# A change to a kernel

A Trainium2 kernel in raw Bass for eight cores. Each change is traced through the code before it is run; then its result is given, and at the end why.

## The inputs

From the reference program:

~~~python
D_MODEL = 2048
BATCH = 32
SEQ = 256
DEPTH = 2
DEC_BATCH = 2
DEC_SEQ = 1024
GRID_W = 64
D_MIX = D_MODEL
D_A = D_MIX // 2
D_B = D_MIX // 4
D_C = D_MIX - D_A - D_B
LRU_BLOCKS = 8
LRU_BW = D_A // LRU_BLOCKS
LRU_C = 8.0
CONV_A_W = 4
FNET_GROUPS = 4
FNET_GW = D_B // FNET_GROUPS
CONV_C_W = 31
D_IN = 2 * D_A + D_B + 2 * D_C
D_FF = ((8 * D_MODEL + 3 * 256 - 1) // (3 * 256)) * 256
N_MOD = 6
EPS = 1e-6
def setup_inputs(seed: int = 0) -> dict:
    key = jax.random.key(seed)
    ks = jax.random.split(key, 32)
    f32 = jnp.float32
    def nrm(k, shape, scale):
        return jax.random.normal(k, shape, f32) * scale
    a0 = jax.random.uniform(ks[12], (DEPTH, 2, D_A), f32, minval=0.9, maxval=0.999)
    return {
        "x_prompt": nrm(ks[0], (BATCH, SEQ, D_MODEL), 1.0),
        "x_sample": nrm(ks[1], (DEC_BATCH, DEC_SEQ, D_MODEL), 1.0),
        "c": nrm(ks[2], (DEC_BATCH, D_MODEL), 1.0),
        "state_lru": nrm(ks[3], (DEC_BATCH, DEPTH, 2, D_A), 1.0),
        "c_ctx": nrm(ks[4], (D_MODEL,), 1.0),
        "w_mod": nrm(ks[5], (DEPTH, D_MODEL, N_MOD * D_MODEL), 0.5 * D_MODEL ** -0.5),
        "b_mod": nrm(ks[6], (DEPTH, N_MOD * D_MODEL), 0.02),
        "norm_mix": 1.0 + nrm(ks[7], (DEPTH, D_MODEL), 0.02),
        "norm_ffn": 1.0 + nrm(ks[8], (DEPTH, D_MODEL), 0.02),
        "w_in": nrm(ks[9], (DEPTH, D_MODEL, D_IN), D_MODEL ** -0.5),
        "conv_a_w": nrm(ks[10], (DEPTH, CONV_A_W, D_A), CONV_A_W ** -0.5),
        "conv_a_b": nrm(ks[11], (DEPTH, D_A), 0.02),
        "lru_wa": nrm(ks[13], (DEPTH, 2, LRU_BLOCKS, LRU_BW, LRU_BW), LRU_BW ** -0.5),
        "lru_ba": nrm(ks[14], (DEPTH, 2, D_A), 0.02),
        "lru_wx": nrm(ks[15], (DEPTH, 2, LRU_BLOCKS, LRU_BW, LRU_BW), LRU_BW ** -0.5),
        "lru_bx": nrm(ks[16], (DEPTH, 2, D_A), 0.02),
        "lru_lam": jnp.log(a0) - jnp.log1p(-a0),
        "conv_c_w": nrm(ks[17], (DEPTH, CONV_C_W, D_C), CONV_C_W ** -0.5),
        "conv_c_b": nrm(ks[18], (DEPTH, D_C), 0.02),
        "ln_c_g": 1.0 + nrm(ks[19], (DEPTH, D_C), 0.02),
        "ln_c_b": nrm(ks[20], (DEPTH, D_C), 0.02),
        "out_norm": 1.0 + nrm(ks[21], (DEPTH, D_MIX), 0.02),
        "w_out": nrm(ks[22], (DEPTH, D_MIX, D_MODEL), D_MIX ** -0.5),
        "w_gu": nrm(ks[23], (DEPTH, D_MODEL, 2 * D_FF), D_MODEL ** -0.5),
        "w_down": nrm(ks[24], (DEPTH, D_FF, D_MODEL), D_FF ** -0.5),
        "final_norm": 1.0 + nrm(ks[25], (D_MODEL,), 0.02),
    }
~~~

## The kernel

This version passes the check below. Parts that the changes do not touch are left out, as marked.

~~~python
import math
from contextlib import ExitStack
import numpy as np
import concourse.bass as bass
import concourse.mybir as mybir
from concourse.bass_utils import run_bass_kernel_spmd
F32 = mybir.dt.float32
BF16 = mybir.dt.bfloat16
AF = mybir.ActivationFunctionType
ALU = mybir.AluOpType
D = 2048
NT = 1280
SEG = 256
NSEG = 5
L = 2
D_A, D_B, D_C = 1024, 512, 512
# ... lines 17 to 20 left out
CH = [(0, 512), (512, 512), (1024, 256)]
CHSEG = [(0, 2), (2, 2), (4, 1)]
CJ = [0, 0, 1]
BLK = 4096
XW, MW = 21790, 10240
FTO = [0, 1, 2, 3, 4, 5, 6, 7, 8, 9, 13, 14, 15, 10, 11, 12]
# ... lines 27 to 36 left out
NPV = _o
# ... lines 38 to 113 left out
def ffn_of(b):
    if b[0] == "mod":
        return 0 if b[1] or b[2] >= 40 else None
# ... lines 117 to 138 stand in the diff
class Signals:
    def __init__(self, nc, es, counts):
        self.of = {n: Sig(es.enter_context(nc.semaphore("s_" + n)), counts.setdefault(n, {})) for n in SIGNALS}
    def __getitem__(self, n):
        return self.of[n]
def build_once(counts):
# ... lines 145 to 148 left out
    main = {b: i for i, b in enumerate(b for b in blocks if b[0] != "P")}
    nmain = len(main)
    dr = {}
    dr["xT"] = nc.dram_tensor("xT", [128, 16, NT], F32, kind="ExternalInput").ap()
    dr["post"] = nc.dram_tensor("post", [128, 640], F32, kind="ExternalInput").ap()
    dr["cv"] = nc.dram_tensor("cv", [128, 32], F32, kind="ExternalInput").ap()
    dr["h0"] = nc.dram_tensor("h0", [128, L * 2 * 8 * NSEG], F32, kind="ExternalInput").ap()
    dr["mask"] = nc.dram_tensor("mask", [128, 4], F32, kind="ExternalInput").ap()
# ... lines 157 to 162 stand in the diff
    dr["st"] = nc.dram_tensor("st", [128, L * 2 * 8 * NSEG], F32, kind="ExternalOutput").ap()
    dr["xs"] = nc.dram_tensor("xs", [128, 16, NT], F32).ap()
    with ExitStack() as es:
        def sb(name, shape, dt):
            return es.enter_context(nc.sbuf_tensor("sb_" + name, shape, dt))
        xr = sb("x", [128, XW], F32)
        hbr = sb("hb", [128, 10240], F32)
        mr = sb("m", [128, MW], F32)
        wr = sb("wr", [128, 3, BLK], BF16)
        pv = sb("pv", [128, NPV], F32)
        modv = sb("modv", [128, L, 96, 2], F32)
        Amod = sb("Amod", [128, L, 2, 16, 2], F32)
# ... lines 175 to 179 left out
        stout = sb("stout", [128, L * 2 * 8 * NSEG], F32)
        maskt = sb("maskt", [128, 4], F32)
        cst = sb("cst", [128, 4], F32)
        ones = sb("ones", [128, 128], BF16)
        dsm = sb("dsm", [128, 1280], BF16)
# ... lines 185 to 190 stand in the diff
        def f32(reg, off, *shape):
            ap = reg[:, off:off + int(np.prod(shape))]
            return ap.rearrange("p (a b) -> p a b", a=shape[0], b=shape[1]) if len(shape) == 2 else ap
        def b16(reg, off, *shape):
            n = int(np.prod(shape))
# ... lines 196 to 202 left out
        post = f32(xr, 21150, 640)
        hb = b16(hbr, 0, 16, NT)
# ... lines 205 to 216 left out
        sq2 = b16(xr, 5120, 2, NT)
        vcs = [f32(xr, 13455, NT), f32(xr, 14735, NT), f32(hbr, 2560, NT), f32(hbr, 3840, NT)]
        T1 = f32(xr, 18590, NT)
        var, mean = f32(hbr, 0, NT), f32(hbr, 1280, NT)
        vpads = [b16(mr, 7680, NSEG, 286), b16(mr, 8395, NSEG, 286)]
        mA, mB, mC = b16(mr, 0, 8, NT), b16(mr, 5120, 4, NT), b16(mr, 7680, 4, NT)
# ... lines 223 to 230 stand in the diff
            return pv[:, PV_OFF[(name, l)]:PV_OFF[(name, l)] + n]
        def modc(l, i, kt, j):
            return modv[:, l, i * 16 + kt, j:j + 1]
# ... lines 234 to 262 left out
        bank_of = {}
        @block.sync
        def _(sp):
# ... lines 266 to 270 left out
            sp.dma_start(out=h0t[:], in_=dr["h0"]).then_inc(*S["h0"].inc(by=16))
            sp.dma_start(out=maskt[:], in_=dr["mask"]).then_inc(*S["mk"].inc(by=16))
            for l in range(L):
                src = dr["xT"] if l == 0 else dr["xs"]
                sp.wait_ge(*S["mA"].at(l, 7))
                if l:
# ... lines 277 to 283 stand in the diff
                    sp.dma_start(out=x[:, kt, :], in_=src[:, kt, :]).then_inc(*S["xin%d" % kt].inc(1 + l, by=16))
                sp.wait_ge(*S["mC"].at(l, 1))
                for kt in (10, 11, 12):
                    sp.dma_start(out=x[:, kt, :], in_=src[:, kt, :]).then_inc(*S["xin%d" % kt].inc(1 + l, by=16))
                for c, (t0, W) in enumerate(CH):
                    for kt in range(16):
# ... lines 290 to 293 left out
                        else:
                            sp.wait_ge(*S["fin"].at(kt, c))
                            sp.dma_start(out=dr["yT"][:, kt, t0:t0 + W],
                                         in_=x[:, kt, t0:t0 + W]).then_inc(*S["yout"].inc(kt, c, by=16))
            sp.wait_ge(*S["st"].at(L - 1, 7, 1))
            sp.dma_start(out=dr["st"], in_=stout[:]).then_inc(*S["yout"].inc("st", by=16))
            sp.wait_ge(*S["yout"].at("st"))
# ... lines 301 to 306 stand in the diff
                    l, n = b[1], b[2]
                    if l or n >= 2:
                        pn = 8 * l + n - 2
                        pool.wait_ge(*S["gate"].at(pn // 8, pn % 8, 5, 1))
                    pool.dma_start(out=lruwb[:, n % 2, :],
                                   in_=dr["lruw"][l * 8 + n]).then_inc(*S["lw%d" % (n % 2)].inc(l, n, by=16))
# ... lines 313 to 319 left out
                src = dr["pstr"][b[2]] if b[0] == "P" else dr["ws"][main[b]]
                pool.dma_start(out=wblk(b, n // 128 if n % 512 else 8),
                               in_=src[:, 0:n].rearrange("p (a b) -> p a b", a=n // 128 if n % 512 else 8,
# ... lines 323 to 329 stand in the diff
                ring_at[ring] = i + 1
                bk = RINGS[ring][i % len(RINGS[ring])]
                if owner[bk] is not None:
                    pe.wait_ge(*owner[bk])
                owner[bk] = release
                bank_of[key] = bk
                return bk
            def group(bank, W, pairs, col=0):
                out = ps[:, bank, col:col + W]
                for i, (lt, rh) in enumerate(pairs):
                    ins = pe.matmul(out, lt, rh, start=(i == 0), stop=(i == len(pairs) - 1))
# ... lines 341 to 343 left out
            def mods(l, *at):
                for ml, b in mods_after(l, at):
# ... lines 346 to 353 left out
                    if (ml, b) == (1, 0):
                        pe.wait_ge(*S["modv"].at(0, 3, 1))
                    for tl in range(2):
# ... lines 357 to 380 stand in the diff
                pe.wait_ge(*landed(b))
                for c, (t0, W) in enumerate(CH):
                    if n == 0:
                        pe.wait_ge(*S["hb"].at(l, 0, c, 15))
                    bk = take("main", ("xa", l, n, c), S["xpad"].at(l, n, c))
                    dense(bk, W, t0, bv, 0, hb, 16).then_inc(*S["xa"].inc(l, n, c))
# ... lines 387 to 406 left out
                            bk = take("main", ("y", l, tile, s), S["ycp"].at(l, tile, s))
# ... lines 408 to 414 left out
                    bk = take("main", ("inb", l, tile, c), S["xbt"].at(l, tile, c))
# ... lines 416 to 424 left out
                    bk = take("main", ("p1", l, h, tile), S["mB"].at(l, h, tile))
# ... lines 426 to 467 left out
            def conv_c(l, j):
# ... lines 469 to 471 left out
                pe.wait_ge(*S["vph"].at(l, j, 1))
                for c, (t0, W) in enumerate(CH):
                    g0, ng = CHSEG[c]
                    bk = take("four", ("cc", l, j, c), S["vc"].at(l, j, c))
                    group(bk, W, [(bv[:, t, :], vpads[j % 2][:, g0:g0 + ng, t:t + 256])
# ... lines 477 to 482 stand in the diff
                mods(l, "C", 0)
                conv_c(l, 0)
                in_c(l, 2)
                mods(l, "C", 1)
                conv_c(l, 1)
                in_c(l, 3)
                mods(l, "C", 2)
# ... lines 490 to 507 stand in the diff
                    t0, W = CH[c]
                    b = ("out1", l, q)
                    bv = wblk(b, 12)
                    if i == 0:
                        pe.wait_ge(*S["msc"].at(l, "B", 3))
                        pe.wait_ge(*S["msc"].at(l, "A", 7))
                    if i % 6 == 0:
                        pe.wait_ge(*landed(b))
                    bk = take("four", ("op", l, i), S["xup"].at(l, "out1", i))
                    col = fl * 128
# ... lines 518 to 529 stand in the diff
                bvs = [wblk((kind, l, r), 4) for r in range(2)]
                if kind == "outC":
                    pe.wait_ge(*S["msc"].at(l, "C", 3))
                for c, (t0, W) in enumerate(CH):
                    for ft in range(16):
                        if c == 0 and ft % 8 == 0:
                            pe.wait_ge(*landed((kind, l, ft // 8)))
                        if kind == "down5" and ft == 0:
                            pe.wait_ge(*S["actb"].at(l, NHT - 1, c))
                        bk = take("four", ("tp", l, kind, c, ft), S["xup"].at(l, kind, c, ft))
                        dense(bk, W, t0, bvs[ft // 8], 128 * (ft % 8), rhs, 4).then_inc(*S["tp"].inc(l, kind, c, ft))
# ... lines 541 to 548 stand in the diff
                    for tl in range(nk):
                        t = q * 8 + tl
# ... lines 551 to 563 left out
                    for i in range(48):
# ... lines 565 to 571 left out
                        bk = take("seven", ("dn", l, q, i), S["xup"].at(l, ("F", q), i))
                        dense(bk, W, t0, wblk(b, 8), 128 * fl, actb, nk).then_inc(*S["dn"].inc(l, q, i))
            pe.wait_ge(*S["init"].at())
# ... lines 575 to 580 stand in the diff
                stage_ab(l)
                stage_c(l)
                stage_out(l)
                tail_pass(l, "outC", mC, ("nf", l))
# ... lines 585 to 587 left out
        def _(act):
            def square(tag, i, c, k, src):
                W = CH[c][1]
                act.activation(out=sqb[:, k % 2, 0:W], in_=src, func=AF.Square, scale=1.0).then_inc(*S["sq"].inc(tag, i, c))
            def norm_square(tag, c, i):
                t0, W = CH[c]
                if c or i >= 2:
                    pk = 16 * c + i - 2
# ... lines 596 to 612 stand in the diff
                               scale=-1.0).then_inc(*S["lrup"].inc(l, 0))
                act.wait_ge(*S["lrup"].at(l, 0))
                act.activation(out=lrup[:, l, 2, :], in_=lrup[:, l, 2, :], func=AF.Ln, scale=1.0,
                               bias=cst[:, 1:2]).then_inc(*S["lrup"].inc(l, 1))
# ... lines 617 to 689 left out
            def glu_gate(l, j, c):
# ... lines 691 to 694 left out
                act.activation(out=T1[:, t0:t0 + W], in_=ps[:, bank_of[("incv", l, j, c, 1)], 0:W], func=AF.Tanh,
                               scale=0.5).then_inc(*S["tg"].inc(l, j, c))
            def conv_out(l, j, c):
                t0, W = CH[c]
                act.wait_ge(*S["cc"].at(l, j, c))
                act.activation(out=vcs[j][:, t0:t0 + W], in_=ps[:, bank_of[("cc", l, j, c)], 0:W], func=AF.Identity,
                               scale=0.5, bias=pvc("ccb", l, j)).then_inc(*S["vc"].inc(l, j, c))
# ... lines 702 to 710 stand in the diff
                               scale=1.0).then_inc(*S["sq"].inc(tag, i))
            def stage_c(l):
# ... lines 713 to 720 left out
                group_square(l, "B", 0)
                group_square(l, "B", 1)
                glu_gate(l, 2, 0)
                group_square(l, "B", 2)
# ... lines 725 to 777 stand in the diff
                        act.wait_ge(*S["xup"].at(l, kind, c, i))
                        norm_square(tag, c, i)
                    root(tag, c, 16)
                    if c and to is not None:
# ... lines 782 to 810 left out
            for l in range(L):
                stage_ab(l)
                stage_c(l)
                stage_out(l)
                tail_pass(l, "outC", ("nf", l), (l, 1))
                ffn(l)
# ... lines 817 to 826 stand in the diff
                dve.wait_ge(*S["mod"].at(l, {0: 31, 2: 63, 1: 79, 3: 95}[part] if l == 0 else 95))
                for j in range(2):
                    dve.tensor_tensor(out=modv[:, l, f0:f1, j], in0=pm[:, f0:f1, j],
                                      in1=pv[:, PV_OFF[("bmod", l)] + f0:PV_OFF[("bmod", l)] + f1],
# ... lines 831 to 847 left out
            def add_pos(kt, at):
# ... lines 849 to 851 left out
                else:
                    tb = post[:, 128 + (kt - 8) * 64:192 + (kt - 8) * 64].unsqueeze(1).to_broadcast([128, 16, 64])
                dve.wait_ge(*S["xin%d" % kt].at(at))
                dve.tensor_tensor(out=xv, in0=xv, in1=tb, op=ALU.add).then_inc(*S["xpos"].inc(at, kt))
            def norm(l, which, c):
# ... lines 857 to 870 stand in the diff
                dve.scalar_tensor_tensor(out=MG[g][:, i, :], in0=MG[g][:, i, :], scalar=pvc("on", l, g0 + i),
                                         in1=rstd[:, :], op0=ALU.mult, op1=ALU.mult).then_inc(*S["msc"].inc(l, g, i))
            def update(bank, gate, l, ft, c, key):
                t0, W = CH[c]
                dve.scalar_tensor_tensor(out=x[:, ft, t0:t0 + W], in0=ps[:, bank, 0:W], scalar=modc(l, gate, ft, CJ[c]),
                                         in1=x[:, ft, t0:t0 + W], op0=ALU.mult, op1=ALU.add).then_inc(*S["xup"].inc(l, *key))
# ... lines 877 to 967 left out
            def stage_c(l):
                for i in range(2):
                    dve.memset(vpads[i][:, :, 0:15], 0.0).then_inc(*S["vph"].inc(l, 4, 2 * i))
                    dve.memset(vpads[i][:, :, 271:286], 0.0).then_inc(*S["vph"].inc(l, 4, 2 * i + 1))
                dve.wait_ge(*S["vph"].at(l, 4, 3))
                glu(l, 0)
                glu(l, 1)
# ... lines 975 to 1015 stand in the diff
                for i in range(48):
                    ft, c = FTO[i // 3], i % 3
                    if c == 0:
                        if l or ft == 4 or ft > 6:
                            if l == 0:
                                add_pos(ft, 1)
                            else:
                                dve.wait_ge(*S["xin%d" % ft].at(2))
                        if l == 0:
# ... lines 1025 to 1060 stand in the diff
                    for tl in range(nk):
                        t = q * 8 + tl
                        if l == 0 and t == 4:
# ... lines 1064 to 1079 left out
                    for i in range(48):
                        ft, c = i // 3, i % 3
                        dve.wait_ge(*S["dn"].at(l, q, i))
                        update(bank_of[("dn", l, q, i)], 5, l, ft, c, (("F", q), i))
            dve.memset(cst[:, 0:1], EPS)
# ... lines 1085 to 1090 stand in the diff
                                     op1=ALU.mult).then_inc(*S["scv"].inc(1))
            dve.wait_ge(*S["scv"].at(1))
            dve.tensor_scalar(out=scv[:], in0=cvth[:], scalar1=0.5, scalar2=None,
                              op0=ALU.mult).then_inc(*S["scv"].inc(2))
            dve.wait_ge(*S["post"].at())
            for kt in range(16):
                add_pos(kt, 0)
            dve.wait_ge(*S["pv"].at())
            dve.wait_ge(*S["h0"].at())
            dve.wait_ge(*S["mk"].at())
# ... lines 1101 to 1108 stand in the diff
            for l in range(L):
                stage_ab(l)
                stage_c(l)
                stage_out(l)
# ... lines 1113 to 1119 left out
    counts = {}
# ... lines 1121 to 1127 left out
    col = (t % 64).astype(np.float32)
    nf = D // 4
# ... lines 1130 to 1132 left out
        return np.concatenate([np.sin(ang), np.cos(ang)], axis=-1)
    return np.concatenate([enc(r), enc(col)], axis=-1).astype(np.float32)
# ... lines 1135 to 1138 left out
    return np.ascontiguousarray(np.concatenate([by_row, by_col], axis=1))
# ... lines 1140 to 1165 left out
    dsm = np.zeros((128, 1280), np.float32)
# ... lines 1167 to 1172 left out
def prepare_inputs(x_prompt, x_sample, c, state_lru, c_ctx, w_mod, b_mod, norm_mix, norm_ffn, w_in,
# ... lines 1174 to 1185 left out
    pv = np.zeros((128, NPV), f32)
# ... lines 1187 to 1204 left out
    main = [b for b, begins, _ in plan() if begins and b[0] != "P"]
    ws = np.zeros((len(main), 128, BLK), f32)
    for i, b in enumerate(main):
        kind = b[0]
# ... lines 1209 to 1249 left out
    lruw = np.zeros((L * 8, 128, 512), f32)
# ... lines 1251 to 1253 left out
    p_full, p_blk, dsm = _dft_mats()
    post = _pos_table()
    pos_zero = np.zeros_like(post)
    in_maps = []
    for core in range(8):
# ... lines 1259 to 1265 left out
        cv = np.stack([_fm(cv0, 16), _fm(c_ctx, 16)], axis=-1).reshape(128, 32)
        h0 = np.zeros((128, L, 2, 8, NSEG), f32)
        if core < 2:
            for l in range(L):
                h0[:, l, 0, :, 0] = _fm(state_lru[core, l, 0], 8)
                h0[:, l, 1, :, 3] = _fm(state_lru[core, l, 1], 8)
        mask = np.zeros((128, 4), f32)
        mask[:, 0:3] = 1.0 if core < 2 else 0.0
# ... lines 1274 to 1280 stand in the diff
    f32 = np.float32
    in_maps = prepare_inputs(**inputs)
    if "nc" not in _CACHE:
# ... lines 1284 to 1292 left out
    for core in range(8):
# ... lines 1294 to 1307 left out
~~~

## The check

Each version is built for the chip and then run in the instruction-level simulator with its race detector on. The run must end, and the outputs must be finite and agree with the reference within bounds. A version can fail by a data race, a semaphore race, a deadlock, NaN or inf, wrong values, a read of memory that it has not written, or a refusal by the build. The simulator fills memory that was never written with NaN and refuses most reads of bytes that still belong to an earlier tile.

## Change 1, to the kernel above

~~~diff
--- before.py
+++ after.py
@@ -117,22 +117,22 @@
     return b[1] if b[0] in ("gu", "down", "down5") else None
 class Sig:
     def __init__(self, sem, counts):
-        self.sem, self.counts, self.n = sem, counts, 0
+        self.sem, self.counts, self.n, self.known = sem, counts, 0, bool(counts)
     def inc(self, *key, by=1):
         self.n += by
         self.counts[key] = self.n
         return self.sem, by
     def at(self, *key):
-        return self.sem, self.counts.get(key, 1)
+        return self.sem, self.counts[key] if self.known else self.counts.get(key, 1)
 SIGNALS = [
-    "pv", "cv", "h0", "mk", "dsm", "post", *("xin%d" % i for i in range(16)), *("w%d" % i for i in range(5)),
+    "pv", "cv", "h0", "mk", "dsm", "id", "post", *("xin%d" % i for i in range(16)), *("w%d" % i for i in range(5)),
     "lw0", "lw1", "yout", "xst",
     "init", "scv", "mod", "modv", "amod", "lrup", "lrupd", "scth", "xpos",
-    "sq", "cs", "rsq", "rst", "nmt", "hb",
+    "sq", "cs", "rsq", "rec", "dgr", "bc", "rst", "nmt", "hb",
     "xa", "xpad", "ph", "conv", "xcb", "gate", "th", "ex", "as2", "sqr", "ya", "gel", "u", "fix", "scan", "st",
     "hsum", "mA",
     "inb", "xbt", "y", "ycp", "p1", "mB",
-    "incv", "tg", "glu", "vph", "cc", "vc", "vcb", "vs", "lnm", "lnq", "lnv", "lsq", "lrs", "ln", "mC",
+    "incv", "tg", "glu", "vph", "cc", "vc", "vcb", "vs", "lnm", "lnq", "lnv", "ln", "mC",
     "msc", "op", "tp", "xup",
     "gu", "sil", "actb", "dn", "fin",
 ]
@@ -157,6 +157,7 @@
     dr["pv"] = nc.dram_tensor("pv", [128, NPV], F32, kind="ExternalInput").ap()
     dr["ws"] = nc.dram_tensor("ws", [nmain, 128, BLK], F32, kind="ExternalInput").ap()
     dr["pstr"] = nc.dram_tensor("pstr", [4, 128, BLK], F32, kind="ExternalInput").ap()
+    dr["id"] = nc.dram_tensor("id", [128, 128], F32, kind="ExternalInput").ap()
     dr["dsm"] = nc.dram_tensor("dsm", [128, 1280], F32, kind="ExternalInput").ap()
     dr["lruw"] = nc.dram_tensor("lruw", [L * 8, 128, 512], F32, kind="ExternalInput").ap()
     dr["yT"] = nc.dram_tensor("yT", [128, 16, NT], F32, kind="ExternalOutput").ap()
@@ -185,6 +186,9 @@
         lruwb = sb("lruwb", [128, 2, 512], BF16)
         sqb = sb("sqb", [128, 2, 512], BF16)
         rstd = sb("rstd", [128, NT], F32)
+        ident = sb("ident", [128, 128], BF16)
+        onesf = sb("onesf", [128, 128], F32)
+        rt = sb("rt", [128, 4, 10], F32)
         ps = es.enter_context(nc.psum_tensor("ps", [128, 8, 512], F32))
         S = Signals(nc, es, counts)
         block = es.enter_context(nc.Block())
@@ -223,8 +227,9 @@
         MG = {"A": mA, "B": mB, "C": mC}
         GROUPS = {"A": (8, 0), "B": (4, 8), "C": (4, 12)}
         actb = b16(mr, 0, 8, NT)
-        tmpf = f32(mr, 5120, 2, 512)
-        th = tmpf
+        th = f32(mr, 5120, 2, 512)
+        tmps = [f32(mr, 5120, 512), f32(mr, 5632, 512), rstd[:, 0:512], rstd[:, 512:1024]]
+        dg = f32(xr, 20480, 512)
         def pvc(name, l, col):
             return pv[:, PV_OFF[(name, l)] + col:PV_OFF[(name, l)] + col + 1]
         def pvs(name, l, n):
@@ -277,7 +282,7 @@
                     sp.wait_ge(*S["xst"].at(15, 2))
                 for kt in (0, 1, 2, 3, 5, 6, 7, 8, 9):
                     sp.dma_start(out=x[:, kt, :], in_=src[:, kt, :]).then_inc(*S["xin%d" % kt].inc(1 + l, by=16))
-                sp.wait_ge(*S["cs"].at(("A", l), 7, 2))
+                sp.wait_ge(*S["cs"].at(("A", l), 7))
                 sp.dma_start(out=x[:, 4, :], in_=src[:, 4, :]).then_inc(*S["xin4"].inc(1 + l, by=16))
                 sp.wait_ge(*S["glu"].at(l, 3, 2))
                 for kt in (13, 14, 15):
@@ -301,6 +306,7 @@
         @block.gpsimd
         def _(pool):
             held, inm = {}, set()
+            pool.dma_start(out=ident[:], in_=dr["id"]).then_inc(*S["id"].inc(by=16))
             pool.dma_start(out=dsm[:], in_=dr["dsm"]).then_inc(*S["dsm"].inc(by=16))
             for b in blocks:
                 if b[0] == "inA":
@@ -323,7 +329,7 @@
                                                          b=128 if n % 512 else n // 8)).then_inc(*S["w%d" % s].inc(*b, by=16))
         @block.tensor
         def _(pe):
-            RINGS = {"main": [0, 1, 2], "gate": [3, 4, 5, 6], "four": [0, 1, 2, 3], "acc": [4, 5, 6],
+            RINGS = {"main": [0, 1, 2], "gate": [3, 4, 5, 6], "four": [0, 1, 2, 3], "b4": [4], "b5": [5], "b6": [6],
                      "seven": [0, 1, 2, 3, 4, 5, 6]}
             def take(ring, key, release):
                 i = ring_at.get(ring, 0)
@@ -357,24 +363,51 @@
                         ft = 2 * b + tl
                         group(7, 2, [(bv[:, kt, tl * 128:(tl + 1) * 128], scv[:, kt * 2:kt * 2 + 2])
                                      for kt in range(16)], col=2 * ft).then_inc(*S["mod"].inc(ml, ft))
-            def colsum1(tag, i, n, c, W, src, first=None):
+            def tok_sums(bk, col, src, first, last):
+                nb = src.shape[1] // 128
+                for i in range(nb):
+                    ins = pe.matmul(ps[:, bk, col + 2 * i:col + 2 * i + 2], src[:, i * 128:(i + 1) * 128], ones[:, 0:2],
+                                    start=first and i == 0, stop=last and i == nb - 1)
+                return ins
+            def norm_sums(tag, c, i):
+                W = CH[c][1]
                 if i == 0:
-                    take("acc", (tag, c), S["rsq"].at(tag, c))
+                    last = ("nm", "nf").index(tag[0]) if tag[0] != "fn" else None
+                    take(("b4", "b5", "b6")[c], (tag, c),
+                         S["fin"].at(15, c) if last is None else S["nmt"].at(tag[1], last, c, 15))
                 pe.wait_ge(*S["sq"].at(tag, i, c))
-                pe.matmul(ps[:, bank_of[(tag, c)], 0:W], ones[:], src, start=(i == 0),
-                          stop=(i == n - 1)).then_inc(*S["cs"].inc(tag, i, c))
-            def norm_sums(tag, c, i):
-                t0, W = CH[c]
-                colsum1(tag, i, 16, c, W, sqb[:, i % 2, 0:W])
+                tok_sums(bank_of[(tag, c)], 0, sqb[:, i % 2, 0:W], i == 0, i == 15).then_inc(*S["cs"].inc(tag, i, c))
+            def spread(tag, c, bk):
+                W = CH[c][1]
+                pe.wait_ge(*S["dgr"].at(tag, c))
+                pe.matmul(ps[:, bk, 0:W], onesf[:], dg[:, 0:W], start=True, stop=True).then_inc(*S["bc"].inc(tag, c))
+            def norm_spread(tag, c):
+                spread(tag, c, bank_of[(tag, c)])
+            def group_spread(tag, c):
+                spread(tag, c, take("b6", ("bc", tag, c), S["rst"].at(tag, c)))
             def group_sums(l, g, i):
                 tag, nt = (g, l), GROUPS[g][0]
-                for c, (t0, W) in enumerate(CH):
-                    if i == 0:
-                        take("acc", (tag, c), S["rsq"].at(tag, c))
-                    if c == 0:
-                        pe.wait_ge(*S["sq"].at(tag, i))
-                    pe.matmul(ps[:, bank_of[(tag, c)], 0:W], ones[:], sq2[:, i % 2, t0:t0 + W], start=(i == 0),
-                              stop=(i == nt - 1)).then_inc(*S["cs"].inc(tag, i, c))
+                if i == 0:
+                    take("b4" if g == "B" else "b5", tag, S["rsq"].at(tag))
+                pe.wait_ge(*S["sq"].at(tag, i))
+                tok_sums(bank_of[tag], 0, sq2[:, i % 2, :], i == 0, i == nt - 1).then_inc(*S["cs"].inc(tag, i))
+            def ln_sums(l, j, c):
+                t0, W = CH[c]
+                if j == 0 and c == 0:
+                    take("b4", ("ln", l), S["lnv"].at(l))
+                bk = bank_of[("ln", l)]
+                pe.wait_ge(*S["vcb"].at(l, j, c))
+                tok_sums(bk, t0 // 64, sqb[:, 0, 0:W], j == 0 and c == 0, False)
+                pe.wait_ge(*S["sq"].at(("L", l), j, c))
+                tok_sums(bk, 20 + t0 // 64, sqb[:, 1, 0:W], False, j == 3 and c == 2).then_inc(*S["vs"].inc(l, j, c))
+            def c_sums(l, j, c):
+                t0, W = CH[c]
+                tag = ("C", l)
+                if j == 0 and c == 0:
+                    take("b5", tag, S["rsq"].at(tag))
+                pe.wait_ge(*S["sq"].at(tag, j, c))
+                tok_sums(bank_of[tag], t0 // 64, sqb[:, (3 * j + c) % 2, 0:W], j == 0 and c == 0,
+                         j == 3 and c == 2).then_inc(*S["cs"].inc(tag, j, c))
             def xa(l, n):
                 b = ("inA", l, n)
                 bv = wblk(b, 16)
@@ -477,6 +510,12 @@
                                   for t in range(31)]).then_inc(*S["cc"].inc(l, j, c))
                     if j == 1:
                         group_sums(l, "A", c)
+                        group_spread(("B", l), c)
+                    if j == 2:
+                        ln_sums(l, 0, c)
+                        group_spread(("A", l), c)
+                    if j == 3:
+                        ln_sums(l, 1, c)
             def stage_c(l):
                 in_c(l, 0)
                 in_c(l, 1)
@@ -490,18 +529,6 @@
                 conv_c(l, 2)
                 conv_c(l, 3)
                 mods(l, "C", 3)
-            def ln_sums(l, k):
-                c, j = k // 4, k % 4
-                t0, W = CH[c]
-                if j == 0:
-                    take("acc", ("lns", l, c), S["lnm"].at(l, c))
-                    take("acc", ("lnq", l, c), S["lnv"].at(l, c))
-                pe.wait_ge(*S["vcb"].at(l, c, j))
-                pe.matmul(ps[:, bank_of[("lns", l, c)], 0:W], ones[:], sqb[:, 0, 0:W], start=(j == 0),
-                          stop=(j == 3)).then_inc(*S["vs"].inc(l, c, j, 0))
-                pe.wait_ge(*S["sq"].at(("L", l), j, c))
-                pe.matmul(ps[:, bank_of[("lnq", l, c)], 0:W], ones[:], sqb[:, 1, 0:W], start=(j == 0),
-                          stop=(j == 3)).then_inc(*S["vs"].inc(l, c, j, 1))
             def stage_out(l):
                 for i in range(48):
                     q, fl, c = i // 6, i // 3 % 2, i % 3
@@ -518,12 +545,14 @@
                     pairs = [(bv[:, kt, col:col + 128], mA[:, kt, t0:t0 + W]) for kt in range(8)]
                     pairs += [(bv[:, 8 + kt, col:col + 128], mB[:, kt, t0:t0 + W]) for kt in range(4)]
                     group(bk, W, pairs).then_inc(*S["op"].inc(l, i))
-                    if 1 <= i <= 12:
-                        ln_sums(l, i - 1)
-                    if 26 <= i <= 37:
-                        k = i - 26
-                        t0, W = CH[k % 3]
-                        colsum1(("C", l), k // 3, 4, k % 3, W, sqb[:, k % 2, 0:W])
+                    if 1 <= i <= 6:
+                        ln_sums(l, 2 + (i - 1) // 3, (i - 1) % 3)
+                    if 11 <= i <= 16:
+                        group_spread((("mean", "lrs")[(i - 11) // 3], l), (i - 11) % 3)
+                    if 22 <= i <= 33:
+                        c_sums(l, (i - 22) // 3, (i - 22) % 3)
+                    if 38 <= i <= 40:
+                        group_spread(("C", l), i - 38)
                     if i % 6 == 5:
                         mods(l, "out1", q)
             def tail_pass(l, kind, rhs, tag):
@@ -541,8 +570,11 @@
                         if c or ft >= 3:
                             k = 16 * c + ft - 3
                             norm_sums(tag, k // 16, k % 16)
+                        if c and ft == 9:
+                            norm_spread(tag, c - 1)
                 for i in range(13, 16):
                     norm_sums(tag, 2, i)
+                norm_spread(tag, 2)
             def ffn(l):
                 for q in range(6):
                     nk = ffn_nk(q)
@@ -575,6 +607,8 @@
             for c in range(3):
                 for i in range(16):
                     norm_sums(("nm", 0), c, i)
+            for c in range(3):
+                norm_spread(("nm", 0), c)
             pe.wait_ge(*S["scv"].at(2))
             mods(0, "start")
             for l in range(L):
@@ -596,17 +630,27 @@
                     act.wait_ge(*S["cs"].at(tag, pk % 16, pk // 16))
                 square(tag, i, c, i, x[:, i, t0:t0 + W])
             def root(tag, c, n):
-                t0, W = CH[c]
-                act.wait_ge(*S["cs"].at(tag, n - 1, c))
-                act.activation(out=rstd[:, t0:t0 + W], in_=ps[:, bank_of[(tag, c)], 0:W], func=AF.Sqrt,
-                               scale=1.0 / (n * 128), bias=cst[:, 0:1]).then_inc(*S["rsq"].inc(tag, c))
+                if c is None:
+                    nb, key = 10, tag
+                    act.wait_ge(*(S["cs"].at(tag, n - 1, 2) if tag[0] == "C" else S["cs"].at(tag, n - 1)))
+                else:
+                    nb, key = CH[c][1] // 128, (tag, c)
+                    act.wait_ge(*S["cs"].at(tag, n - 1, c))
+                act.activation(out=rt[:, c or 0, 0:nb], in_=ps[:, bank_of[key], 0:2 * nb:2], func=AF.Sqrt,
+                               scale=1.0 / (n * 128),
+                               bias=cst[:, 0:1]).then_inc(*(S["rsq"].inc(tag) if c is None else S["rsq"].inc(tag, c)))
+            def spread_out(tag, c, to):
+                t0, W = CH[c]
+                act.wait_ge(*S["bc"].at(tag, c))
+                act.activation(out=to[:, t0:t0 + W], in_=ps[:, bank_of[("bc", tag, c)], 0:W], func=AF.Copy,
+                               scale=1.0).then_inc(*S["rst"].inc(tag, c))
             def shift(l, which, c):
                 si = 0 if which == 0 else 3
                 t0, W = CH[c]
                 act.wait_ge(*S["modv"].at(l, which, 1))
                 for kt in range(16):
                     act.wait_ge(*S["nmt"].at(l, which, c, kt))
-                    act.activation(out=hb[:, kt, t0:t0 + W], in_=tmpf[:, kt % 2, 0:W], func=AF.Identity, scale=1.0,
+                    act.activation(out=hb[:, kt, t0:t0 + W], in_=tmps[kt % 4][:, 0:W], func=AF.Identity, scale=1.0,
                                    bias=modc(l, si, kt, CJ[c])).then_inc(*S["hb"].inc(l, which, c, kt))
             def lru_params(l):
                 act.activation(out=lrup[:, l, 2, :], in_=pvs("lam", l, 16), func=AF.Exp,
@@ -702,9 +746,9 @@
             def group_square(l, g, i):
                 tag = (g, l)
                 if i >= 2:
-                    act.wait_ge(*S["cs"].at(tag, i - 2, 2))
+                    act.wait_ge(*S["cs"].at(tag, i - 2))
                 elif g == "A":
-                    act.wait_ge(*S["cs"].at(("B", l), i + 2, 2))
+                    act.wait_ge(*S["cs"].at(("B", l), i + 2))
                 if g == "A":
                     act.wait_ge(*S["mA"].at(l, i))
                 act.activation(out=sq2[:, i % 2, :], in_=MG[g][:, i, :], func=AF.Square,
@@ -725,53 +769,66 @@
                 glu_gate(l, 2, 1)
                 group_square(l, "B", 3)
                 glu_gate(l, 2, 2)
-                for c in range(3):
-                    root(("B", l), c, 4)
+                root(("B", l), None, 4)
                 group_square(l, "A", 0)
                 group_square(l, "A", 1)
                 for c in range(3):
                     conv_out(l, 1, c)
                     group_square(l, "A", 2 + c)
+                    spread_out(("B", l), c, rstd)
                 glu_gate(l, 3, 0)
                 group_square(l, "A", 5)
                 group_square(l, "A", 6)
                 glu_gate(l, 3, 1)
                 group_square(l, "A", 7)
                 glu_gate(l, 3, 2)
+                root(("A", l), None, 8)
+                ln_parts(l, 0, 0)
                 act.wait_ge(*S["msc"].at(l, "B", 3))
                 for c in range(3):
-                    root(("A", l), c, 8)
+                    conv_out(l, 2, c)
+                    if c < 2:
+                        ln_parts(l, 0, c + 1)
+                    else:
+                        ln_parts(l, 1, 0)
+                    spread_out(("A", l), c, rstd)
+                for c in range(3):
+                    conv_out(l, 3, c)
+                    if c < 2:
+                        ln_parts(l, 1, c + 1)
+            def ln_parts(l, j, c):
+                t0, W = CH[c]
+                act.wait_ge(*S["vc"].at(l, j, c))
+                if j or c:
+                    act.wait_ge(*S["vs"].at(l, (3 * j + c - 1) // 3, (3 * j + c - 1) % 3))
+                act.activation(out=sqb[:, 0, 0:W], in_=vcs[j][:, t0:t0 + W], func=AF.Copy,
+                               scale=1.0).then_inc(*S["vcb"].inc(l, j, c))
+                square(("L", l), j, c, 1, vcs[j][:, t0:t0 + W])
+            def stage_out(l):
                 for j in (2, 3):
                     for c in range(3):
-                        conv_out(l, j, c)
-            def stage_out(l):
-                for k in range(12):
-                    c, j = k // 4, k % 4
-                    t0, W = CH[c]
-                    act.wait_ge(*S["vc"].at(l, j, c))
-                    if k:
-                        act.wait_ge(*S["vs"].at(l, (k - 1) // 4, (k - 1) % 4, 1))
-                    act.activation(out=sqb[:, 0, 0:W], in_=vcs[j][:, t0:t0 + W], func=AF.Copy,
-                                   scale=1.0).then_inc(*S["vcb"].inc(l, c, j))
-                    square(("L", l), j, c, 1, vcs[j][:, t0:t0 + W])
-                for c, (t0, W) in enumerate(CH):
-                    act.wait_ge(*S["lnv"].at(l, c))
-                    act.activation(out=var[:, t0:t0 + W], in_=var[:, t0:t0 + W], func=AF.Sqrt, scale=1.0,
-                                   bias=cst[:, 0:1]).then_inc(*S["lsq"].inc(l, c))
+                        ln_parts(l, j, c)
+                act.wait_ge(*S["lnv"].at(l))
+                act.activation(out=rt[:, 3, :], in_=rt[:, 3, :], func=AF.Sqrt, scale=1.0,
+                               bias=cst[:, 0:1]).then_inc(*S["rsq"].inc(("lrs", l)))
+                act.wait_ge(*S["msc"].at(l, "A", 7))
+                for c in range(3):
+                    spread_out(("mean", l), c, mean)
+                for c in range(3):
+                    spread_out(("lrs", l), c, rstd)
                 for j in range(4):
                     act.wait_ge(*S["ln"].at(l, j, 1))
                     act.activation(out=mC[:, j, :], in_=vcs[j], func=AF.Silu, scale=pvc("lng", l, j),
                                    bias=pvc("lnb", l, j)).then_inc(*S["mC"].inc(l, j))
-                for k in range(12):
-                    j, c = k // 3, k % 3
-                    t0, W = CH[c]
-                    if c == 0:
-                        act.wait_ge(*S["mC"].at(l, j))
-                    if k >= 2:
-                        act.wait_ge(*S["cs"].at(("C", l), (k - 2) // 3, (k - 2) % 3))
-                    square(("C", l), j, c, k, mC[:, j, t0:t0 + W])
+                    act.wait_ge(*S["mC"].at(l, j))
+                    for c, (t0, W) in enumerate(CH):
+                        k = 3 * j + c
+                        if k >= 2:
+                            act.wait_ge(*S["cs"].at(("C", l), (k - 2) // 3, (k - 2) % 3))
+                        square(("C", l), j, c, k, mC[:, j, t0:t0 + W])
+                root(("C", l), None, 4)
                 for c in range(3):
-                    root(("C", l), c, 4)
+                    spread_out(("C", l), c, rstd)
             def tail_pass(l, kind, tag, to):
                 for c in range(3):
                     for i in range(16):
@@ -817,10 +874,29 @@
                 tail_pass(l, "down5", ("nm", 1) if l == 0 else ("fn", 0), (1, 0) if l == 0 else None)
         @block.vector
         def _(dve):
+            spreads = None
             def recip(tag, c):
-                t0, W = CH[c]
-                dve.wait_ge(*S["rsq"].at(tag, c))
-                dve.reciprocal(out=rstd[:, t0:t0 + W], in_=rstd[:, t0:t0 + W]).then_inc(*S["rst"].inc(tag, c))
+                nb = 10 if c is None else CH[c][1] // 128
+                r = rt[:, 3 if tag[0] == "lrs" else (c or 0), 0:nb]
+                key = (tag,) if c is None else (tag, c)
+                dve.wait_ge(*S["rsq"].at(*key))
+                dve.reciprocal(out=r, in_=r).then_inc(*S["rec"].inc(*key))
+                dve.wait_ge(*S["rec"].at(*key))
+            def diagonal(tag, c, r):
+                nonlocal spreads
+                nb = CH[c][1] // 128
+                if spreads is not None:
+                    dve.wait_ge(*spreads)
+                spreads = S["bc"].at(tag, c)
+                dve.tensor_tensor(out=dg[:, 0:128 * nb].rearrange("p (a b) -> p a b", a=nb, b=128),
+                                  in0=ident[:].unsqueeze(1).to_broadcast([128, nb, 128]),
+                                  in1=r.unsqueeze(2).to_broadcast([128, nb, 128]),
+                                  op=ALU.mult).then_inc(*S["dgr"].inc(tag, c))
+            def norm_prep(tag, c):
+                recip(tag, c)
+                diagonal(tag, c, rt[:, c, 0:CH[c][1] // 128])
+            def group_prep(tag, c, row=0):
+                diagonal(tag, c, rt[:, row, CH[c][0] // 128:(CH[c][0] + CH[c][1]) // 128])
             def mod_final(l, part):
                 pm = ps[:, 7, 0:192].rearrange("p (f j) -> p f j", f=96, j=2)
                 f0, f1 = {0: (0, 32), 2: (32, 48), 1: (48, 80), 3: (80, 96)}[part]
@@ -857,14 +933,17 @@
                 tag = (("nm", "nf")[which], l)
                 t0, W = CH[c]
                 dve.wait_ge(*S["amod"].at(l, which, 1))
-                dve.wait_ge(*S["rst"].at(tag, c))
+                dve.wait_ge(*S["bc"].at(tag, c))
                 for kt in range(16):
                     k = 16 * c + kt
-                    if k >= 2:
-                        dve.wait_ge(*S["hb"].at(l, which, (k - 2) // 16, (k - 2) % 16))
-                    dve.scalar_tensor_tensor(out=tmpf[:, kt % 2, 0:W], in0=x[:, kt, t0:t0 + W],
-                                             scalar=Amod[:, l, which, kt, CJ[c]:CJ[c] + 1], in1=rstd[:, t0:t0 + W],
+                    if k >= 4:
+                        dve.wait_ge(*S["hb"].at(l, which, (k - 4) // 16, (k - 4) % 16))
+                    dve.scalar_tensor_tensor(out=tmps[kt % 4][:, 0:W], in0=x[:, kt, t0:t0 + W],
+                                             scalar=Amod[:, l, which, kt, CJ[c]:CJ[c] + 1],
+                                             in1=ps[:, bank_of[(tag, c)], 0:W],
                                              op0=ALU.mult, op1=ALU.mult).then_inc(*S["nmt"].inc(l, which, c, kt))
+                    if c == 1 and kt == 3 and (l, which) != (0, 0):
+                        norm_prep(tag, 2)
             def scale_group(l, g, i):
                 nt, g0 = GROUPS[g]
                 dve.wait_ge(*S["rst"].at((g, l), 2))
@@ -975,41 +1054,38 @@
                 if l == 0:
                     mod_final(0, 2)
                 glu(l, 2)
+                recip(("B", l), None)
                 for c in range(3):
-                    recip(("B", l), c)
+                    group_prep(("B", l), c)
                 for i in range(4):
                     scale_group(l, "B", i)
                 glu(l, 3)
+                recip(("A", l), None)
                 for c in range(3):
-                    recip(("A", l), c)
+                    group_prep(("A", l), c)
                 for i in range(8):
                     scale_group(l, "A", i)
                 if l == 0:
                     for kt in (0, 1, 2, 3, 5, 6):
                         add_pos(kt, 1)
-            def ln_stats(l, c):
-                t0, W = CH[c]
-                dve.wait_ge(*S["vs"].at(l, c, 3, 1))
-                dve.tensor_scalar(out=mean[:, t0:t0 + W], in0=ps[:, bank_of[("lns", l, c)], 0:W], scalar1=1.0 / D_C,
-                                  scalar2=None, op0=ALU.mult).then_inc(*S["lnm"].inc(l, c))
-                dve.wait_ge(*S["lnm"].at(l, c))
-                dve.tensor_tensor(out=var[:, t0:t0 + W], in0=mean[:, t0:t0 + W], in1=mean[:, t0:t0 + W],
-                                  op=ALU.mult).then_inc(*S["lnq"].inc(l, c))
-                dve.wait_ge(*S["lnq"].at(l, c))
-                dve.scalar_tensor_tensor(out=var[:, t0:t0 + W], in0=ps[:, bank_of[("lnq", l, c)], 0:W], scalar=1.0 / D_C,
-                                         in1=var[:, t0:t0 + W], op0=ALU.mult,
-                                         op1=ALU.subtract).then_inc(*S["lnv"].inc(l, c))
-            def ln_recip(l, c):
-                t0, W = CH[c]
-                dve.wait_ge(*S["lsq"].at(l, c))
-                dve.reciprocal(out=rstd[:, t0:t0 + W], in_=var[:, t0:t0 + W]).then_inc(*S["lrs"].inc(l, c))
+            def ln_stats(l):
+                bk = bank_of[("ln", l)]
+                dve.wait_ge(*S["vs"].at(l, 3, 2))
+                dve.tensor_scalar(out=rt[:, 1, :], in0=ps[:, bk, 0:20:2], scalar1=1.0 / D_C, scalar2=None,
+                                  op0=ALU.mult).then_inc(*S["lnm"].inc(l))
+                dve.wait_ge(*S["lnm"].at(l))
+                dve.tensor_tensor(out=rt[:, 2, :], in0=rt[:, 1, :], in1=rt[:, 1, :],
+                                  op=ALU.mult).then_inc(*S["lnq"].inc(l))
+                dve.wait_ge(*S["lnq"].at(l))
+                dve.scalar_tensor_tensor(out=rt[:, 3, :], in0=ps[:, bk, 20:40:2], scalar=1.0 / D_C, in1=rt[:, 2, :],
+                                         op0=ALU.mult, op1=ALU.subtract).then_inc(*S["lnv"].inc(l))
             def ln_apply(l, j, h):
                 if h == 0:
-                    dve.wait_ge(*S["vc"].at(l, j, 2))
+                    dve.wait_ge(*S["rst"].at(("mean", l), 2))
                     dve.tensor_tensor(out=vcs[j], in0=vcs[j], in1=mean, op=ALU.subtract).then_inc(*S["ln"].inc(l, j, 0))
                 else:
                     dve.wait_ge(*S["ln"].at(l, j, 0))
-                    dve.wait_ge(*S["lrs"].at(l, 2))
+                    dve.wait_ge(*S["rst"].at(("lrs", l), 2))
                     dve.tensor_tensor(out=vcs[j], in0=vcs[j], in1=rstd[:, :], op=ALU.mult).then_inc(*S["ln"].inc(l, j, 1))
             def stage_out(l):
                 dve.wait_ge(*S["modv"].at(l, 2, 1))
@@ -1025,36 +1101,42 @@
                             dve.wait_ge(*S["xpos"].at(1, ft))
                     dve.wait_ge(*S["op"].at(l, i))
                     update(bank_of[("op", l, i)], 2, l, ft, c, ("out1", i))
-                    if i in (5, 9, 13):
-                        ln_stats(l, (i - 5) // 4)
-                    if i in (15, 17, 18):
-                        ln_recip(l, {15: 0, 17: 1, 18: 2}[i])
-                    if 19 <= i <= 26:
-                        ln_apply(l, (i - 19) // 2, (i - 19) % 2)
-                    if 40 <= i <= 42:
-                        recip(("C", l), i - 40)
-                    if 43 <= i <= 46:
-                        scale_group(l, "C", i - 43)
+                    if i == 7:
+                        ln_stats(l)
+                    if i == 8:
+                        recip(("lrs", l), None)
+                    if 9 <= i <= 14:
+                        group_prep((("mean", "lrs")[(i - 9) // 3], l), (i - 9) % 3, (1, 3)[(i - 9) // 3])
+                    if 17 <= i <= 24:
+                        ln_apply(l, (i - 17) // 2, (i - 17) % 2)
+                    if i == 35:
+                        recip(("C", l), None)
+                    if 36 <= i <= 38:
+                        group_prep(("C", l), i - 36)
+                    if 42 <= i <= 45:
+                        scale_group(l, "C", i - 42)
             def tail_pass(l, kind, gate, tag, to):
                 for c in range(3):
                     for ft in range(16):
                         dve.wait_ge(*S["tp"].at(l, kind, c, ft))
                         update(bank_of[("tp", l, kind, c, ft)], gate, l, ft, c, (kind, c, ft))
+                        if c and ft == 5:
+                            norm_prep(tag, c - 1)
                     if c:
-                        recip(tag, c - 1)
                         after(c - 1, to)
-                recip(tag, 2)
                 after(2, to)
             def after(c, to):
                 if to is not None:
                     norm(*to, c)
                     return
                 t0, W = CH[c]
-                dve.wait_ge(*S["rst"].at(("fn", 0), c))
+                dve.wait_ge(*S["bc"].at(("fn", 0), c))
                 for kt in range(16):
                     dve.scalar_tensor_tensor(out=x[:, kt, t0:t0 + W], in0=x[:, kt, t0:t0 + W], scalar=pvc("fn", 0, kt),
-                                             in1=rstd[:, t0:t0 + W], op0=ALU.mult,
+                                             in1=ps[:, bank_of[(("fn", 0), c)], 0:W], op0=ALU.mult,
                                              op1=ALU.mult).then_inc(*S["fin"].inc(kt, c))
+                    if c == 1 and kt == 3:
+                        norm_prep(("fn", 0), 2)
             def ffn(l):
                 for q in range(6):
                     nk = ffn_nk(q)
@@ -1085,6 +1167,7 @@
             dve.memset(cst[:, 1:2], 1.0)
             dve.memset(cst[:, 2:3], 0.0)
             dve.memset(stout[:], 0.0)
+            dve.memset(onesf[:], 1.0)
             dve.memset(ones[:], 1.0).then_inc(*S["init"].inc())
             dve.wait_ge(*S["scth"].at())
             dve.scalar_tensor_tensor(out=cvth[:], in0=cvth[:], scalar=1.0, in1=cvt[:], op0=ALU.add,
@@ -1101,8 +1184,9 @@
             dve.wait_ge(*S["dsm"].at())
             for l in range(L):
                 lru_params(l)
+            dve.wait_ge(*S["id"].at())
             for c in range(3):
-                recip(("nm", 0), c)
+                norm_prep(("nm", 0), c)
             mod_final(0, 0)
             for c in range(3):
                 norm(0, 0, c)
@@ -1274,7 +1358,7 @@
         in_maps.append({
             "xT": xT, "post": post if core < 2 else pos_zero, "cv": np.ascontiguousarray(cv),
             "h0": np.ascontiguousarray(h0.reshape(128, -1)), "mask": mask, "pv": pv, "ws": ws,
-            "pstr": p_full if core < 2 else p_blk, "dsm": dsm, "lruw": lruw,
+            "pstr": p_full if core < 2 else p_blk, "dsm": dsm, "id": np.eye(128, dtype=f32), "lruw": lruw,
         })
     return in_maps
 def kernel(**inputs):
~~~

### Trace

1. Hunks in order.
- `Sig.at`: on the second build a missing key raises. `SIGNALS` gains `id`, `rec`, `dgr`, `bc`, loses `lsq`, `lrs`.
- New DRAM `id`; SBUF `ident`, `onesf`, `rt`; views `tmps` (two over `rstd`), `dg` at `xr` 20480.
- sync: `cs` key loses its chunk. gpsimd: DMA of `ident`.
- PE: ring `acc` becomes `b4`, `b5`, `b6`; sums become 2-column matmuls; `spread` is an fp32 matmul of `onesf` and `dg`; calls moved in conv_c, stage_out, tail_pass, start.
- ACT: `root` on small tiles, `spread_out`, four-deep `shift`, `ln_parts`.
- DVE: `recip`, `diagonal`, preps, `norm` reads PSUM, one `ln_stats`, new stage_out slots. Host: `np.eye`.

2. Arithmetic of the sums. `pe.matmul(..., src[:, i*128:(i+1)*128], ones[:, 0:2], ...)` puts token q of block i on partition q, in columns 2i and 2i+1. `ps[:, bank, 0:2*nb:2]` reads r[q,i]. `diagonal` gives dg[p, 128i+q] = ident[p,q]·r[p,i], and all-ones over it gives r[q,i] on every partition at column 128i+q. For chunk 2, t0=1024: `t0 // 64` = 16 and the row slice is 8:10; 16/2 = 8 agrees.

3. Do several column groups in one bank lose sums? `start=first and i == 0` fires once per bank group. The Trainium skill's PSUM page says that first_mm clears the bits of the whole bank on the quadrants and that later matmuls overwrite where the bit is clear. For `ln`, only j=0, c=0 starts; block 1, the square columns 20.. and chunks 1 and 2 find clear bits, then j=1..3 accumulate. One group per bank: B in b4, A in b5, ln in b4, C in b5, spreads in b6. Nothing is wiped.

4. Bank handover. `norm_spread` rewrites the norm's own bank. Its `dgr` follows `rec`, which follows ACT's `rsq`, so the sums were read. The release is `S["nmt"].at(tag[1], last, c, 15)`, matching `inc(l, which, c, kt)`; for fn it is `fin.at(15,c)`, matching `inc(kt, c)`. ln takes b4 after B's `rsq`; C takes b5 after A's `rsq`; after a layer's first, each b6 spread waits the prior `rst`. Bank owners are shared by all rings, so gate and seven users also wait.

5. Operand legality. `norm` has one PSUM tensor input (`in1`) and writes SBUF. ACT reads PSUM with a step of 2 columns and writes SBUF. fp32 matmul operands match, 512 columns at most. The `ident` cast DMA is issued from gpsimd, as the skill's DMA page requires. `onesf` is set before `ones` on the same queue, and `dve.wait_ge(*S["id"].at())` precedes the first diagonal.

6. `dg` lifetime. `x` is 16·1280 = 20480 floats and `post` starts at 21150; `dg` is 20480..20992. T1 ends at 19870. Lines 205 to 216 are left out, so another view there cannot be excluded. In the printed code each use is fenced: `spreads` makes the next diagonal wait the last `bc`, norm's `bc` precedes `nmt`, and the group spreads precede `rst`, which `scale_group` or `ln_apply` awaits. A scratch view overlapping x tile 15 would have to follow that same norm.

7. `rt` rows. Row 0: root A could overwrite B's values under a diagonal; but ACT runs `spread_out(("B", l), c, rstd)` for c=2 first, whose `bc` follows that diagonal. Root C follows A's spreads likewise. Row 1 (mean) is rewritten by the tail's root c=1 after mean's `bc`. Row 3 passes `lnv`, `rsq`, `rec` in turn.

8. `rstd` lifetime. B's scale versus the A spread: `act.wait_ge(*S["msc"].at(l, "B", 3))`. A versus lrs: the wait on `msc` A,7. lrs versus C: ACT has waited `ln` j=3,1. C versus `tmps[2:]`: outC needs `msc` C,3, and DVE waits `tp`. `shift` awaits `nmt`, and `norm` waits hb at k-4, matching four buffers.

9. Does stage_c deadlock? PE conv_c(1), c=0: `cc`, A sum 0, then spread B 0, needing DVE's glu(2), recip B and prep; ACT's root B precedes. c=1: b6 needs rst B,0; ACT does conv_out(1,0), square A2 (cs A,0 exists), spread_out. c=2 repeats that. conv_c(2) needs rsq A, so all A sums must come earlier; lines 426 to 467 are left out, and conv_c shows only 0..2, so 3..7 lie before it. ACT's `ln_parts(l, 0, c+1)` waits vs(0,c), issued before spread A c; ln_parts(1,0) needs vs(0,2), issued at c=2. conv_c(3) consumes (1,0..2) in the same way.

10. stage_out. PE sums (2,0)..(3,2) at i=1..6; DVE ln_stats at i=7. DVE i=10 waits bc(mean,0), from PE at i=11, whose bank needs only xup 7. DVE i=14 waits bc(lrs,1), from PE i=15, needing xup 11. DVE i=18 waits rst(lrs,2), from PE i=16. PE c_sums at i=22, 25, 28, 31 need ln of j=0..3 at DVE i=18, 20, 22, 24. DVE i=35 needs the sums through PE i=33. DVE i=38 waits bc(C,1), from PE i=39, needing xup 35. All precede.

11. tail_pass. DVE at c=1, ft=5 needs rsq(tag,0), whose last sum PE issued at c=1, ft=2. PE ft=9 spreads. DVE's norm c=0 stalls at kt=4 until shift 0, after root(tag,1), whose sum comes at PE c=2, ft=2; those banks are released by c=1 updates. In norm c=1, kt=3, `norm_prep(tag, 2)` needs root 2, which ACT runs before shift 1; kt 0..3 need only hb of c=0. No cycle. At start all sums precede spreads, and preps precede norms; ACT's start order is partly left out.

12. Keys and removed waits. `rsq` is bumped by `(tag,)` for groups and `lrs`, read alike; `vs` now has (l,j,c) on both sides; `cs` for A is (tag,i), including sync. `ln_apply` dropped `vc`, but rst(mean,2) follows `vs`, hence every conv_out and square read of `vcs`. `sqb` reuse at C k=0,1 follows `lnv`.

13. Space in bytes: xr 87160, hb 40960, m 40960, wr 24576, modv 1536, Amod 512, stout 640, small 32, ones 256, dsm 2560, lruwb 2048, sqb 2048, rstd 5120 give 208408. The new tiles add 256+512+160 = 928, making 209336. `pv` and lines 175 to 179 are left out; about 2016 for pv from the parameter list and about 1400 for the rest would give near 212750, under the skill's approximate 208 KiB, 212992. That is close, but no printed line exceeds it.

14. Forecast. No fault was found. The riskiest access is the shared `dg`, closed by `dve.wait_ge(*spreads)`; the remaining doubts are the hidden `xr` views and the space margin. A pass is expected.

Verdict before the run: it passes the check (chance of passing: 77 in 100).

### Result

The version passed the check. It also gave the right result on a Trainium2 chip.

## Why change 1 passed

A near version failed with a data race:

~~~text
RaceCondition: Single-core race (core 0)
WRITE(sb_x) without proper synchronization with prior op WRITE(sb_x) that updates s_xin4 to 32, but this WRITE only waited on s_xin4 >= 16. The prior op is SDMA packets on HWDGE queue of SP (qSPDynamicHW) engines 0,1,2,3,4,5,6,7,8,9,10,11,12,13,14,15 (#30 on engine 0).
Prior Instruction I-78 :  SP DMACopy out=[dt.float32@sb_x_set+5120:[[21790, 128], [1, 1280]]] in=[dt.float32@xT_set+5120:[[20480, 128], [1, 1280]]] queue=qSPDynamicHW mode=Copy oob_is_err=True cce_op=AluOpType.bypass single_packet=False ant_dge_precooked=True  update:S[s_xin4]+=16
[cut]
~~~

From that version to this one:

~~~diff
--- before.py
+++ after.py
@@ -118,5 +118,5 @@
 class Sig:
     def __init__(self, sem, counts):
-        self.sem, self.counts, self.n = sem, counts, 0
+        self.sem, self.counts, self.n, self.known = sem, counts, 0, bool(counts)
     def inc(self, *key, by=1):
         self.n += by
@@ -124,5 +124,5 @@
         return self.sem, by
     def at(self, *key):
-        return self.sem, self.counts.get(key, 1)
+        return self.sem, self.counts[key] if self.known else self.counts.get(key, 1)
 SIGNALS = [
     "pv", "cv", "h0", "mk", "dsm", "id", "post", *("xin%d" % i for i in range(16)), *("w%d" % i for i in range(5)),
@@ -283,5 +283,5 @@
                 for kt in (0, 1, 2, 3, 5, 6, 7, 8, 9):
                     sp.dma_start(out=x[:, kt, :], in_=src[:, kt, :]).then_inc(*S["xin%d" % kt].inc(1 + l, by=16))
-                sp.wait_ge(*S["cs"].at(("A", l), 7, 2))
+                sp.wait_ge(*S["cs"].at(("A", l), 7))
                 sp.dma_start(out=x[:, 4, :], in_=src[:, 4, :]).then_inc(*S["xin4"].inc(1 + l, by=16))
                 sp.wait_ge(*S["glu"].at(l, 3, 2))
~~~

The easiest place to break is the reload of x tile 4. `sq2 = b16(xr, 5120, 2, NT)` covers floats 5120 to 6399 of `xr`, exactly the 1280 floats of that tile. The sync engine may overwrite them only when PE has summed the last A square.

The change makes `group_sums` increment `cs` once per tile with the key `(tag, i)`, so the sync wait must read `S["cs"].at(("A", l), 7)`, as it does. PE increments that count after waiting on `sq`, so the squares are written and read before the DMA starts.

The near version kept `.at(("A", l), 7, 2)`. Nothing records that key any more, and `counts.get(key, 1)` turned it into a wait for `cs` at 1, which the first norm sum meets. Its run reports I-78, a DMA from `xT` to offset 5120 that takes `s_xin4` to 32, racing with a write that had waited only for 16, the initial load. The cut message does not name that write; it is likely an ACT write into `sq2`. In the kernel before the change, the chunk key existed.

The new `self.counts[key] if self.known` raises on a missing key once counts are known, instead of defaulting. These rules come from the code; the race comes from the message.

The trace in hindsight. Step 12 decided it: "`cs` for A is (tag,i), including sync" is the match whose absence broke the near version. It closes in half a line, without saying that `sq2` lies on tile 4 or that a stale key would become a wait for 1; step 1 had noted that a missing key now raises.

Four points rested on unseen lines: the other `xr` views in step 6, A sums 3 to 7 in step 9, ACT's order at the start and its shifts in the tail in step 11, and the estimates for `pv` and the rest in step 13, whose printed sum of 208408 + 928 = 209336 recounts. The pass settles that the build found space and that the simulator met no race or deadlock there. The chip's right result is a separate run.

To carry over. When a change alters the key under which a semaphore count is recorded, look up every wait on that semaphore on all engines, and check what the lookup returns for a key that is no longer recorded.
